# A change to a kernel

A Trainium2 kernel in raw Bass. Each change is traced through the code before it is run; then its result is given, and at the end why.

## The inputs

From the reference program:

~~~python
D_MODEL = 1024
BATCH = 1
SEQ = 512
DEPTH = 2
HEAD_DIM = 64
Q_BLOCK = 128
EPS = 1e-6
NEG_INF = -1e30
A_HEADS = 8
A_PATTERNS = ((128, 1), (512, 4), (2048, 16))
B_HEADS = 4
B_DK = 64
B_DV = 128
B_GATE_RANK = 16
B_GATE_TAU = 16.0
B_CHUNK = 64
C_HEADS = 8
C_KV_HEADS = 2
C_WINDOW = 128
D_HEADS = 8
D_Q_RANK = 384
D_KV_RANK = 256
D_NOPE = 64
D_ROPE = 32
D_V = 64
ROPE_BASE = 10000.0
D_FF = -(-8 * D_MODEL // (3 * 256)) * 256
L0_IN_SIZES = (A_HEADS * HEAD_DIM, A_HEADS * HEAD_DIM, A_HEADS * HEAD_DIM,
               B_HEADS * B_DK, B_HEADS * B_DK, B_HEADS * B_DV, B_HEADS * B_DV, B_GATE_RANK)
L0_IN = sum(L0_IN_SIZES)
L0_MIX = A_HEADS * HEAD_DIM + B_HEADS * B_DV
L1_IN_SIZES = (C_HEADS * HEAD_DIM, C_KV_HEADS * HEAD_DIM, C_KV_HEADS * HEAD_DIM,
               D_Q_RANK, D_KV_RANK, D_ROPE)
L1_IN = sum(L1_IN_SIZES)
L1_MIX = C_HEADS * HEAD_DIM + D_HEADS * D_V
N_EVEN = (DEPTH + 1) // 2
N_ODD = DEPTH // 2
GRID_W = 64
CTX_LEN = 256
N_MIXERS = 2
def setup_inputs(seed=0):
    out = dict(first_inputs(seed))
    for name, value in second_inputs(seed + 1).items():
        if name != "x":
            out[name + "_2"] = value
    return out
def setup_inputs(seed=0):
    import zlib
    import numpy as np
    out = dict(_drawn_inputs(seed))
    spreads = {}
    factors = {'norm_ffn_post': 3.097,
     'gla_norm': 3.304,
     'mla_q_norm': 8.0,
     'mla_kv_norm': 7.469,
     'ctx_2': 2.899,
     'c_ctx_2': 3.631,
     'norm1_g_2': 2.757,
     'norm2_g_2': 3.103,
     'ga_b_in_2': 8.0,
     'ga_ln_g_2': 8.0,
     'ga_ln_b_2': 8.0,
     'ga_b_s_2': 5.233,
     'ga_b_out_2': 8.0,
     'rw_w1_2': 8.0,
     'rw_w2_2': 8.0,
     'rw_a0_2': 3.274,
     'rw_a1_2': 6.447,
     'rw_a2_2': 6.36,
     'rw_k_k_2': 172.128,
     'rw_k_a_2': 2.945,
     'rw_ln_g_2': 6.78,
     'rw_ln_b_2': 62.059,
     'moe_b_grp_2': 8.0,
     'moe_b_exp_2': 8.0,
     'swa_sinks': 24.155}
    for name, (base, spread) in spreads.items():
        noise = np.random.default_rng([zlib.crc32(name.encode()), seed]).standard_normal(out[name].shape)
        drawn = base * np.exp(spread * noise) if base else spread * noise
        out[name] = jnp.asarray(drawn.astype(out[name].dtype))
    for name, factor in factors.items():
        out[name] = (out[name] * factor).astype(out[name].dtype)
    return out
~~~

## The kernel

This version passes the check below. Parts that the changes do not touch are left out, as marked.

~~~python
import math
from contextlib import ExitStack
import numpy as np
import concourse.bass as bass
from concourse import mybir
F32 = mybir.dt.float32
F32R = mybir.dt.float32r
I32 = mybir.dt.int32
ACT = mybir.ActivationFunctionType
ALU = mybir.AluOpType
AX = mybir.AxisListType
P = 128
D = 1024
SEQ = 512
CTX = 256
ALL = SEQ + CTX
KD = D // P
NT = SEQ // P
NA = ALL // P
BANK = 512
EPS = 1e-6
class Stage:
# ... lines 23 to 29 left out
    def sb(self, name, shape, dt=F32):
        return self.stack.enter_context(self.nc.sbuf_tensor(f"{self.name}_{name}", shape, dt))
    def ps(self, name, shape, dt=F32):
        return self.stack.enter_context(self.nc.psum_tensor(f"{self.name}_{name}", shape, dt))
# ... lines 34 to 65 left out
def project(nc, name, hT, n_tok, jobs, const=None, parts=None, mix=None):
# ... lines 67 to 187 left out
        self.tiles = [mem.enter_context(nc.sbuf_tensor(f"{name}_w{b}", [P, width], F32, **sides)) for b in range(ring)]
# ... lines 189 to 192 left out
def project_split(nc, name, S, idle, hT, n_tok, jobs, parts=None, aside=None, fetch=None, shift=None, ring=4, ahead=None, stored=None):
    RAW = len(ahead.tiles) if ahead else ring
    with Stage(nc, name) as st:
        KT = jobs[0]["w"].shape[0] // P
        w = ahead.tiles if ahead else [st.sb(f"w{b}", [P, BANK]) for b in range(RAW)]
        w_hi, w_lo = ([st.sb(f"w_{n}{u}", [P, BANK], F32R) for u in range(2)] for n in ("hi", "lo"))
        x_hi, x_lo = ([st.sb(f"x_{n}{u}", [P, hT.shape[2]], F32R) for u in range(2)] for n in ("hi", "lo"))
# ... lines 200 to 356 left out
        ps = ps[:, 0:columns or ps.shape[1]]
# ... lines 358 to 361 left out
def norm_transpose(nc, name, S, tiles, hT, cols=None, rows=None, h_dram=None, scaled=True, lo=None):
    T = len(tiles)
# ... lines 364 to 515 left out
def even_mixer(nc, name, S, qka, qkb, vrt, gT, bias, wg, brow, tri, normt, hT, following):
# ... lines 517 to 523 left out
    with Stage(nc, name) as st:
# ... lines 525 to 530 left out
        cum, mid, last = st.sb("cum", [P, SEQ]), st.sb("mid", [P, SEQ]), st.sb("last", [P, SEQ])
# ... lines 532 to 559 left out
        with st.block() as block:
# ... lines 561 to 715 left out
            def _(dve):
# ... lines 717 to 724 left out
                def invert(n):
                    dve.wait_ge(exp_ready, 2 * n + 2)
                    nc.vector.reciprocal(rden[:, n, :], den[:, n, :]).then_inc(den_turned, 1)
# ... lines 728 to 736 left out
                invert(0)
                dve.wait_ge(z_biased, 2)
                nc.vector.tensor_scalar(low[:], z[:], 0.0, 1.0 / 16, ALU.min, ALU.mult).then_inc(low_made, 1)
                for m in range(SLOTS):
# ... lines 741 to 746 left out
                    if u == 0 and x + 1 < UNITS:
                        invert(x + 1)
# ... lines 749 to 817 left out
class FirstUnit:
    def __init__(self, nc, name, mem, w_gate_up):
        self.nc, self.source = nc, w_gate_up[0:1].rearrange("a p g k f -> (a p) g k f")
        self.w = mem.enter_context(nc.sbuf_tensor(name + "_w", [P, 2, KD, P], F32, side="right"))
        self.hi, self.lo = (mem.enter_context(nc.sbuf_tensor(f"{name}_w_{n}0", [P, 2, KD, P], F32R, side="right")) for n in ("hi", "lo"))
# ... lines 823 to 825 left out
    def split_high(self, act):
        act.wait_ge(self.loaded, 16)
        for g in range(2):
            self.nc.scalar.activation(self.hi[:, g], self.w[:, g], ACT.Copy).then_inc(self.hi_made, 1)
    def split_low(self, pool):
        for g in range(2):
            pool.wait_ge(self.hi_made, g + 1)
            self.nc.gpsimd.tensor_tensor(self.lo[:, g], self.w[:, g], self.hi[:, g], ALU.subtract)
def swiglu_up(nc, name, S, first, h_hi, h_lo, w_gate_up, guT, ada_w, ada_b, gcol, cols, mods, rows, rows_stored, spare, following):
# ... lines 835 to 842 left out
    with Stage(nc, name) as st:
        w = first.w
        w_hi, w_lo = [first.hi, st.sb("w_hi1", [P, 2, KD, P], F32R)], [first.lo, st.sb("w_lo1", [P, 2, KD, P], F32R)]
        sg = [st.sb(f"gate{u}", [P, SEQ]) for u in range(2)]
        acc = st.sb("ada", [P, 2, AC])
        acc_hi, acc_lo = (st.sb(f"ada_{n}", [P, 2, AC], F32R) for n in ("hi", "lo"))
# ... lines 849 to 862 left out
        AHEAD = 2
        with st.block() as block:
# ... lines 865 to 908 left out
            def _(pe):
                pe.sem_inc(up_ready, AHEAD)
                def unit(s, u):
                    pe.wait_ge(multiplied, s - 1 + AHEAD)
# ... lines 913 to 952 left out
            def _(act):
                act.sem_inc(hi_made, 2)
                def split(s, u):
                    act.wait_ge(loaded, 16 * s + 16)
                    act.wait_ge(up_ready, s - 1 + AHEAD)
                    for g in range(2):
                        nc.scalar.activation(w_hi[u][:, g], w[:, g], ACT.Copy).then_inc(hi_made, 1)
                def gate(s, u):
                    act.wait_ge(gate_ready, s + 1)
                    act.wait_ge(multiplied, s - 1 + AHEAD)
# ... lines 963 to 986 left out
            def _(dve):
                dve.sem_inc(multiplied, AHEAD)
# ... lines 989 to 1012 left out
                def multiply(s, u):
                    dve.wait_ge(gated, s + 1)
                    dve.wait_ge(up_ready, s + 1 + AHEAD)
# ... lines 1016 to 1053 left out
def odd_mixer(nc, name, S, qkc, vq, kvr, w_uq, w_ukv, bias, sink_rows, causal, ropeF, ropeT, q_gain, kv_gain, hT, following):
# ... lines 1055 to 1059 left out
    TURN, KPE, QN, KN, X0, X1, V = range(7)
# ... lines 1061 to 1064 left out
    with Stage(nc, name) as st:
# ... lines 1066 to 1101 left out
        with st.block() as block:
# ... lines 1103 to 1238 left out
            def _(dve):
# ... lines 1240 to 1251 left out
                def invert(n):
                    dve.wait_ge(exp_ready, 2 * n + 2)
                    nc.vector.reciprocal(rden[:, n, :], den[:, n, :]).then_inc(den_turned, 1)
# ... lines 1255 to 1261 left out
                invert(0)
                for m in range(SLOTS):
# ... lines 1264 to 1270 left out
                    if u == 0 and x + 1 < UNITS:
                        invert(x + 1)
# ... lines 1273 to 1331 left out
def project_bridge(nc, name, S, hT, w, post_row, x_tiles, dest=None, gain_row=None, lo=None, first=None, late=None, cols=None, ctx=(), ctx_rows=None, ahead=None, following=None):
# ... lines 1333 to 1335 left out
    T = len(x_tiles)
    with Stage(nc, name) as st:
        raw = ahead.tiles if ahead else [st.sb(f"w{b}", [P, D]) for b in range(RAW)]
        w_hi, w_lo = ([st.sb(f"w_{n}{u}", [P, D], F32R) for u in range(RING)] for n in ("hi", "lo"))
        x_hi, x_lo = ([st.sb(f"x_{n}{u}", [P, SEQ], F32R) for u in range(RING)] for n in ("hi", "lo"))
# ... lines 1341 to 1361 left out
        def place(x, t, h):
            return x[:, 4 * h:4 * h + 4, t * P:(t + 1) * P]
        with st.block() as block:
# ... lines 1365 to 1442 left out
            def _(act):
                squares, rsteps, squares2, rsteps2 = Chain(act, squared), Chain(act, rstd_step), Chain(act, squared2), Chain(act, rstd2_step)
                def move(t):
                    for h in range(2) if lo is not None else (0,):
                        act.wait_ge(turned, 2 * t + h + 1)
                        if cols is None:
                            nc.scalar.activation(place(dest, t, h), turned_bank(t, h), ACT.Copy).then_inc(act_moved, 1)
                        else:
                            move_columns(t, cols, t * P).then_inc(act_moved, 1)
# ... lines 1452 to 1476 left out
                for t in range(T):
# ... lines 1478 to 1486 left out
                    if t:
                        move(t - 1)
# ... lines 1489 to 1496 left out
                if dest is not None:
                    move(T - 1)
            @block.vector
            def _(dve):
                gains = Chain(dve, gained)
                def move(t):
                    for h in range(2) if lo is not None else (1,):
                        if lo is not None:
                            dve.wait_ge(act_moved, 2 * t + h + 1)
                            nc.vector.tensor_tensor(place(lo, t, h), turned_bank(t, h), place(dest, t, h), ALU.subtract).then_inc(dve_moved, 1)
                        else:
                            dve.wait_ge(turned, 2 * t + h + 1)
                            if cols is None:
                                nc.vector.tensor_copy(place(dest, t, h), turned_bank(t, h)).then_inc(dve_moved, 1)
                            else:
                                move_columns(t, cols, t * P).then_inc(dve_moved, 1)
# ... lines 1513 to 1529 left out
                for t in range(T):
# ... lines 1531 to 1538 left out
                    if t:
                        move(t - 1)
# ... lines 1541 to 1549 left out
                if dest is not None:
                    move(T - 1)
# ... lines 1552 to 1554 left out
def start(nc, name, S, early, later, cond, x_tiles, x_rows, hT, gain, following):
    T = len(x_tiles)
    with Stage(nc, name) as st:
# ... lines 1558 to 1563 left out
        with st.block() as block:
# ... lines 1565 to 1573 left out
            def _(act):
# ... lines 1575 to 1582 left out
                def invert(t):
                    act.wait_ge(x_loaded[t], 16)
                    steps.step(nc.scalar.activation(junk[:], x_tiles[t], ACT.Square, accum_out=ss[:, t:t + 1]))
                    steps.step(nc.scalar.activation(ln_ms[:, t:t + 1], ss[:, t:t + 1], ACT.Ln, scale=1.0 / D, bias=S.eps6[:, 0:1]))
                    nc.scalar.activation(rstd[:, t:t + 1], ln_ms[:, t:t + 1], ACT.Exp, scale=-0.5).then_inc(rstd_made, 1)
                def move(t):
                    act.wait_ge(turned, 2 * t + 1)
                    for d in range(4):
                        nc.scalar.activation(hT[:, d, t * P:(t + 1) * P], banks[2 * t][:, d, :], ACT.Identity, scale=gain[:, d:d + 1])
                invert(0)
                for t in range(T):
                    if t + 1 < T:
                        invert(t + 1)
                    move(t)
            @block.vector
            def _(dve):
# ... lines 1599 to 1601 left out
                def move(t):
                    dve.wait_ge(turned, 2 * t + 2)
                    for d in range(4):
                        nc.vector.tensor_scalar(hT[:, 4 + d, t * P:(t + 1) * P], banks[2 * t + 1][:, d, :], gain[:, 4 + d:5 + d], None, ALU.mult)
                normal(0)
                for t in range(T):
                    if t + 1 < T:
                        normal(t + 1)
                    move(t)
# ... lines 1611 to 1620 left out
def first_block(nc, S, a, x_tiles, c_tiles, hT_all, mods, first_rows, after):
    hT = hT_all[:, :, 0:SEQ]
    c = {}
    at = 0
# ... lines 1625 to 1628 left out
    with ExitStack() as mem:
        def sb(n, shape):
            return mem.enter_context(nc.sbuf_tensor(n, shape, F32))
# ... lines 1632 to 1649 left out
    with ExitStack() as mem:
        with mo_memory, ExitStack() as pair:
            hi, lo = (pair.enter_context(nc.sbuf_tensor(f"f0_h_{n}", [P, KD, SEQ], F32R, side="right")) for n in ("hi", "lo"))
            first = FirstUnit(nc, "f0u", pair, a["ffn_w_gate_up"][0])
            project_bridge(nc, "mo0", S, hT, a["ab_w_out"], a["norm_mix_post"][0], x_tiles, hi, a["norm_ffn_pre"][0], lo, first=first, ahead=mo_rows)
# ... lines 1655 to 1657 left out
            swiglu_up(nc, "f0u", S, first, hi, lo, a["ffn_w_gate_up"][0], guT, a["ada_w_2"][0], a["ada_b_2"][0],
# ... lines 1659 to 1663 left out
    with ExitStack() as mem:
        def sb(n, shape):
            return mem.enter_context(nc.sbuf_tensor(n, shape, F32))
# ... lines 1667 to 1684 left out
    with ExitStack() as mem:
        with mo_memory, ExitStack() as pair:
            hi, lo = (pair.enter_context(nc.sbuf_tensor(f"f1_h_{n}", [P, KD, SEQ], F32R, side="right")) for n in ("hi", "lo"))
            first = FirstUnit(nc, "f1u", pair, a["ffn_w_gate_up"][1])
            project_bridge(nc, "mo1", S, hT, a["cd_w_out"], a["norm_mix_post"][1], x_tiles, hi, a["norm_ffn_pre"][1], lo, first=first, ahead=mo_rows)
# ... lines 1690 to 1692 left out
            swiglu_up(nc, "f1u", S, first, hi, lo, a["ffn_w_gate_up"][1], guT, a["ada_w_2"][1], a["ada_b_2"][1],
                      S.rw_norm1, S.mod_cols[1], mods[1], rows, rows_stored, hT, down_rows)
        S.gmi_memory, S.gmi_rows = after, RowsAhead(nc, "gmi_rows", after, a["ga_w_in_2"][:, 0:BANK], 3, "right")
# ... lines 1696 to 1723 left out
E_GROUPS, E_PER, N_EXP, HID = 4, 8, 32, 512
# ... lines 1725 to 1729 left out
def gate_project(nc, name, S, uT, v, stats, ln_cols, ws, offset, ws_loaded, w_out, tiles, streams, gate_rows, R, H):
    gain, shift = ln_cols
    T, G = len(tiles), 3
# ... lines 1733 to 1738 left out
    with Stage(nc, name) as st:
        raw = [st.sb(f"w{b}", [P, BANK]) for b in range(RAW)]
        w_hi, w_lo = ([st.sb(f"w_{n}{u}", [P, D], F32R) for u in range(RING)] for n in ("hi", "lo"))
        x_hi, x_lo = ([st.sb(f"x_{n}{u}", [P, W], F32R) for u in range(RING)] for n in ("hi", "lo"))
# ... lines 1743 to 1775 left out
        with st.block() as block:
# ... lines 1777 to 1901 left out
            def _(act):
# ... lines 1903 to 1907 left out
                def invert(t):
                    act.wait_ge(residual_made, t + 1)
                    squares.step(nc.scalar.activation(xn[t], tiles[t], ACT.Square, accum_out=ss[:, t:t + 1]))
                    squares.step(nc.scalar.activation(ln_ms[:, t:t + 1], ss[:, t:t + 1], ACT.Ln, scale=1.0 / D, bias=S.eps6[:, 0:1]))
                    nc.scalar.activation(rstd[:, t:t + 1], ln_ms[:, t:t + 1], ACT.Exp, scale=-0.5).then_inc(rstd_made, 1)
                def move(t, h, bank):
                    act.wait_ge(turned, 2 * t + h + 1)
                    if h == 0 and 0 < t < G:
                        act.wait_ge(logit_done, t)
                    nc.scalar.activation(xT_of(t)[:, 4 * h:4 * h + 4, :], bank[:].rearrange("p (d n) -> p d n", d=4), ACT.Copy).then_inc(copied, 1)
# ... lines 1918 to 1925 left out
                for s in range(N):
# ... lines 1927 to 1935 left out
                    for t in range(G):
                        if s == KT + 2 + 4 * t:
                            invert(t)
                        if s == KT + 5 + 4 * t:
                            move(t, 0, banks[TURN])
                        if s == KT + 6 + 4 * t:
                            move(t, 1, banks[TURN])
                invert(G)
                for t in range(G, T):
                    if t + 1 < T:
                        invert(t + 1)
                    for h in range(2):
                        move(t, h, banks[2 * (t - G) + h])
# ... lines 1949 to 2036 left out
def route(nc, name, S, H, T, spill_pairs, prefill):
# ... lines 2038 to 2040 left out
    with Stage(nc, name) as st:
# ... lines 2042 to 2045 left out
        rank4, rank8, before, tokens, evens, steps_of, base, spill = (H.consts[n] for n in ("rank4", "rank8", "before", "tokens", "evens", "steps", "base", "spill"))
# ... lines 2047 to 2053 left out
        diff, ediff, den, share = sb("diff", [P, T]), sb("ediff", [P, T]), sb("den", [P, T]), sb("share", [P, T])
        E = [sb(f"E{n}", [P, T, 4, 8]) for n in range(2)]
        both, ahead = sb("both", [P, T, N_EXP]), sb("ahead", [P, T + 1, N_EXP])
        over = sb("over", [P, N_EXP, M])
        counts, blocks, ends, starts = sb("counts", [P, N_EXP]), sb("blocks", [P, N_EXP]), sb("ends", [P, N_EXP]), sb("starts", [P, N_EXP])
        place, late, picked = sb("place", [P, T, N_EXP]), sb("late", [P, T, N_EXP]), sb("picked", [P, T, N_EXP])
# ... lines 2060 to 2076 left out
        with st.block() as block:
# ... lines 2078 to 2083 left out
            def _(pool):
# ... lines 2085 to 2087 left out
                for n in range(2):
                    for w in range(H.streams):
                        of = slice(0, min(NT, T)) if w == 0 else slice(NT, T)
                        width = of.stop - of.start
                        share = weight[:, n, of].rearrange("p (t o) -> p t o", o=1).broadcast_to([P, width, n_pairs])
                        nc.gpsimd.tensor_tensor(in_slot[:, n, of, 1 + w], in_pair[:, n, of], share, ALU.mult).then_inc(shares_made, 1)
# ... lines 2094 to 2113 left out
            def _(dve):
# ... lines 2115 to 2164 left out
                c.mark(V.tensor_tensor(place[:], p_pos[:], table_row(base[:], N_EXP), ALU.add))
                c.step(V.scalar_tensor_tensor(out=late[:], in0=p_pos[:], scalar=float(UNIT), in1=table_row(starts[:], N_EXP), op0=ALU.is_ge, op1=ALU.mult))
                c.step(V.tensor_tensor(place[:], place[:], late[:], ALU.add))
                for n in range(2):
                    c.step(V.tensor_tensor(picked[:], place[:], E[n][:].rearrange("p t g e -> p t (g e)"), ALU.mult))
# ... lines 2170 to 2206 left out
        at = 0
# ... lines 2208 to 2245 left out
    T = len(tiles)
# ... lines 2247 to 2318 left out
class LastShares:
    def __init__(self, nc, name, mem, T):
        def sb(n, shape, dt):
            return mem.enter_context(nc.sbuf_tensor(f"{name}_{n}", shape, dt))
        self.place = sb("place", [P, T * P], F32R)
        self.hi, self.lo = sb("y_hi", [P, D], F32R), sb("y_lo", [P, D], F32R)
SHARES = {4: (0, 2, 2, 1, 2, 1), 6: (1, 3, 3, 2, 2, 1)}
def experts_run(nc, name, S, spill_pairs, H, w_gu, w_d, tiles, gate_rows, token_row, spare, last, ring, slot_loaded, late, last_row, ahead):
    KH = HID // P
    GU = KD // 2
    T, G = len(tiles), len(gate_rows)
# ... lines 2330 to 2337 left out
    with Stage(nc, name) as st:
# ... lines 2339 to 2357 left out
        y_scaled, y_hi_made, y_lo_made, scattered, shares_added = (st.sem(n) for n in ("y_scaled", "y_hi_made", "y_lo_made", "scattered", "shares_added"))
# ... lines 2359 to 2365 left out
        def share_of(k):
            return k % T, cols[k // T], k // T
        with st.block() as block:
# ... lines 2369 to 2422 left out
            def _(pe):
# ... lines 2424 to 2430 left out
                def scatter(i, point):
                    for k in range(first_share[point], first_share[point + 1]):
                        t, c, h = share_of(k)
                        if k == 0:
                            pe.wait_ge(place_made, i + 1)
                            pe.wait_ge(y_scaled, 2 * i + 2)
                        if t == 0:
                            pe.wait_ge(y_lo_made, 2 * i + h + 1)
                        if 3 <= k < ASIDE:
                            pe.wait_ge(shares_added, B * i + B + k - 2)
                        at = slice(t * P, (t + 1) * P)
                        nc.tensor.matmul(share_bank(k)[:], last.place[:, at], last.hi[:, c], start=True, stop=False)
                        nc.tensor.matmul(share_bank(k)[:], last.place[:, at], last.lo[:, c], start=False, stop=True).then_inc(scattered, 1)
                def weights(s, half, second):
                    place = ahead.of(s, half) if second else None
                    return ring[:, s, half] if place is None else place[0]
# ... lines 2447 to 2455 left out
                def pair(i, first=False, second=False):
# ... lines 2457 to 2459 left out
                    if not first:
                        pe.wait_ge(shares_added, B * i + B)
                    for s in range(GU):
# ... lines 2463 to 2470 left out
                        if s < GU - 1 and not first:
                            scatter(i, s)
                    pe.wait_ge(gathered, 16 * i + 32)
                    turn_x()
                    if not first:
                        scatter(i, GU - 1)
                        scatter(i, GU)
# ... lines 2478 to 2481 left out
                    if not first:
                        scatter(i, GU + 1)
                    pe.wait_ge(a_copied, i + 1)
                    if not first:
                        pe.wait_ge(shares_added, B * i + B + ASIDE)
# ... lines 2487 to 2495 left out
                pe.sem_inc(scattered, B)
# ... lines 2497 to 2506 left out
            def _(act):
                spilled = spilled_pairs(act)
                def copy_x():
                    nc.scalar.activation(xT[:, 0:4, :], p_x[0][:], ACT.Copy).then_inc(x_copied[0], 1)
                def pair(i):
                    act.wait_ge(slot_used, RING * i + GU)
                    act.wait_ge(gated, i + 1)
                    nc.scalar.activation(sg[:], p_g[:], ACT.Silu).then_inc(silu_ready, 1)
                    act.wait_ge(a_turned, i + 1)
                    nc.scalar.activation(aT[:], p_a[:], ACT.Copy).then_inc(a_copied, 1)
                    act.wait_ge(x_turned, 2 * i + 3)
                    copy_x()
                    for h, c in enumerate(cols):
                        act.wait_ge(y_scaled, 2 * i + h + 3)
                        nc.scalar.activation(last.hi[:, c], yg[:, c], ACT.Copy).then_inc(y_hi_made, 1)
                act.wait_ge(x_turned, 1)
                copy_x()
                with act.Fori(0, BASE_PAIRS) as i:
                    pair(i)
                with act.Fori(0, spill_pairs) as j:
                    with act.If(j < spilled):
                        pair(j + BASE_PAIRS)
            @block.vector
            def _(dve):
                V = nc.vector
                spilled = spilled_pairs(dve)
                def copy_x():
                    V.tensor_copy(xT[:, 4:8, :], p_x[1][:]).then_inc(x_copied[1], 1)
                def add_shares(i, point):
                    for k in range(first_share[point], first_share[point + 1]):
                        t, c, _ = share_of(k)
                        dve.wait_ge(scattered, B * i + k + 1)
                        V.tensor_tensor(tiles[t][:, c], tiles[t][:, c], share_bank(k)[:], ALU.add).then_inc(shares_added, 1)
                def next_rows(i):
                    V.tensor_copy(rows[:], H.table[:, bass.ds(i + 1, 1)]).then_inc(rows_ready, 1)
                def pair(i, first=False):
                    next_rows(i)
                    if not first:
                        dve.wait_ge(shares_added, B * i + B)
                        for s in range(GU - 1):
                            add_shares(i, s)
                    dve.wait_ge(silu_ready, i + 1)
                    dve.wait_ge(slot_used, RING * i + GU)
                    V.tensor_tensor(act_in[:], sg[:], p_u[:], ALU.mult).then_inc(gated, 1)
                    if not first:
                        add_shares(i, GU - 1)
                        add_shares(i, GU)
                        add_shares(i, GU + 1)
                    dve.wait_ge(x_turned, 2 * i + 4)
                    copy_x()
                    if first:
                        dve.wait_ge(rows_loaded, 16 * n_rows)
                    V.tensor_copy(here[:], H.slots[:, :, bass.ds(i, 1)]).then_inc(here_read, 1)
                    dve.wait_ge(here_read, i + 1)
                    V.tensor_scalar(last.place[:], iota, here[:, 0, :], None, ALU.is_equal).then_inc(place_made, 1)
                    ins = V.tensor_scalar(grow, gates[0], here[:, 1, :], None, ALU.mult)
                    if G > 1:
                        ins.then_inc(grow_step, 1)
                        dve.wait_ge(grow_step, i + 1)
                        ins = V.scalar_tensor_tensor(out=grow, in0=gates[1], scalar=here[:, 2, :], in1=grow, op0=ALU.mult, op1=ALU.add)
                    ins.then_inc(grow_made, 1)
                    dve.wait_ge(grow_made, i + 1)
                    dve.wait_ge(slot_used, RING * i + RING)
                    for h, c in enumerate(cols):
                        V.tensor_tensor(yg[:, c], p_y[h][:], grow[:, c], ALU.mult).then_inc(y_scaled, 1)
                    for h, c in enumerate(cols):
                        dve.wait_ge(y_scaled, 2 * i + h + 3)
                        dve.wait_ge(y_hi_made, 2 * i + h + 1)
                        V.tensor_tensor(last.lo[:, c], yg[:, c], last.hi[:, c], ALU.subtract).then_inc(y_lo_made, 1)
                dve.sem_inc(gated, 1)
                dve.sem_inc(shares_added, 2 * B)
                dve.sem_inc(place_made, 1)
                dve.sem_inc(y_lo_made, 2)
                dve.sem_inc(y_scaled, 2)
                dve.wait_ge(x_turned, 2)
                copy_x()
                pair(0, first=True)
                with dve.Fori(1, BASE_PAIRS) as i:
                    pair(i)
                with dve.Fori(0, spill_pairs) as j:
                    with dve.If(j < spilled):
# ... lines 2588 to 2604 stand in the diff
            @block.sync
            def _(sp):
                if following:
                    following.load(sp)
                if hT is None:
                    for t in range(T):
                        sp.wait_ge(scaled, t + 1)
                        sp.dma_start(out[t * P:(t + 1) * P, :], tiles[t][0]).then_inc(stored, 16)
                    sp.wait_ge(stored, 16 * T)
            @block.scalar
            def _(act):
                steps = Chain(act, act_step)
                def invert(t):
                    act.wait_ge(shares_added, 2 * t + 2)
                    steps.step(nc.scalar.activation(junk[:], tiles[t][0], ACT.Square, accum_out=ss[:, t:t + 1]))
                    steps.step(nc.scalar.activation(ln_ms[:, t:t + 1], ss[:, t:t + 1], ACT.Ln, scale=1.0 / D, bias=S.eps6[:, 0:1]))
                    nc.scalar.activation(rstd[:, t:t + 1], ln_ms[:, t:t + 1], ACT.Exp, scale=-0.5).then_inc(rstd_made, 1)
# ... lines 2622 to 2644 stand in the diff
                    if hT is None:
                        V.scalar_tensor_tensor(out=tiles[t][0], in0=tiles[t][0], scalar=rstd[:, t:t + 1], in1=gain, op0=ALU.mult, op1=ALU.mult).then_inc(scaled, 1)
                    else:
                        if t >= 2:
                            dve.wait_ge(turned, t - 1)
                        V.tensor_scalar(diag[t % 2][:], S.ident[:], rstd[:, t:t + 1], None, ALU.mult).then_inc(diagonal_made, 1)
# ... lines 2651 to 2677 stand in the diff
                        pe.wait_ge(act_moved, t - TURNS + 1)
                        pe.wait_ge(dve_moved, t - TURNS + 1)
                    for d in range(KD):
# ... lines 2681 to 2691 stand in the diff
            "before": (i[:, None] < i[None, :]).astype(np.float32),
            "evens": np.tile(np.arange(0, 2 * max(SPILL_PAIRS), 2, dtype=np.float32), (P, 1)),
            "unit_steps": np.tile(np.arange(UNIT, 2 * NA * UNIT, UNIT, dtype=np.float32), (P, 1)),
            "unit_base": np.tile(np.arange(0, N_EXP * UNIT, UNIT, dtype=np.float32), (P, 1)),
            "unit_spill": np.tile(UNIT * (N_EXP - 1 - np.arange(N_EXP, dtype=np.float32)), (P, 1)),
            "token_row": np.arange(NA * P, dtype=np.float32),
            "token_ids": (np.arange(NA)[None, :] * P + i[:, None]).astype(np.float32)}
SECOND_COLS = (("norm1_g_2", 2 * KD), ("ga_b_in_2_u", W_GMLP // P), ("ga_ln_g_2", GROUPS), ("ga_ln_b_2", GROUPS))
class Routing:
    def __init__(self, nc, name, mem, a, T, streams, spill_pairs):
        def sb(n, shape, dt=F32):
            return mem.enter_context(nc.sbuf_tensor(f"{name}_{n}", shape, dt))
        n_pairs = BASE_PAIRS + spill_pairs
        self.h = dram(nc, name + "_h", [T * P, D])
        self.h_stored = nc.alloc_semaphore(name + "_h_stored")
        self.weight = sb("weight", [P, 2, T])
        self.streams = streams
        self.slots = sb("slots", [P, 1 + streams, n_pairs])
        self.consts, self.loads = {}, []
        for n, (w, src, dt) in route_consts(a, T, spill_pairs).items():
            self.consts[n] = sb(n, [P, w], dt)
            self.loads.append((self.consts[n][:], src))
        self.table, self.rows, self.spilled = sb("table", [P, n_pairs + 1], I32), sb("first_rows", [P, 1], I32), sb("spilled", [1, 2 * spill_pairs + 1], I32)
        self.logits = sb("logits", [P, T, 36])
EARLY_SLOTS = (5, 4)
class ExtraSlots:
    def __init__(self, places, loaded):
        self.places, self.loaded = places, loaded
    def of(self, s, half):
        for n, (slot, side, tile) in enumerate(self.places):
            if (slot, side) == (s, half):
                return tile, self.loaded[n]
        return None
def moe(nc, name, S, a, layer, streams, R, H, sum_sq, gate_rows, spare, finish, last_row=None):
    tiles = [(t, w) for ts, w in streams for t in ts]
    T = len(tiles)
    spill_pairs = SPILL_PAIRS[layer]
    assert 2 * spill_pairs >= 2 * T * P // UNIT - 1
    w_gu, w_d = a["moe_w_gu_2"][layer], a["moe_w_down_2"][layer]
    slot_loaded = S.ring_sems[layer]
    GU = KD // 2
    with ExitStack() as shares:
        last = LastShares(nc, name + "_last", shares, T)
        with nc.sbuf_tensor(f"{name}_ring", [P, RING, 2, 2, D], F32) as ring, nc.sbuf_tensor(f"{name}_extra", [P, 2, 2, D], F32) as extra:
            first = [(ring[:, s, half], slot_source(s, half, w_gu, w_d), slot_loaded[s]) for s in range(RING) for half in range(2)]
            ahead = ExtraSlots([(0, 0, extra[:, 0]), (0, 1, extra[:, 1]), (1, 0, spare[-1].rearrange("p (k f) -> p k f", k=2))], [nc.alloc_semaphore(f"{name}_extra_loaded{n}") for n in range(3)])
            second = [(dst, slot_source(s, 2 + half, w_gu, w_d), done) for (s, half, dst), done in zip(ahead.places, ahead.loaded)]
            early, late = first[0:2 * EARLY_SLOTS[layer]], first[2 * EARLY_SLOTS[layer]:] + second
            with ExitStack() as mem:
                if sum_sq is not None:
                    xn = [mem.enter_context(nc.sbuf_tensor(f"{name}_xn{t}", [P, D], F32)) for t in range(T)]
                    moe_front(nc, name + "f", S, [t for t, _ in tiles], [w for _, w in tiles], R, sum_sq, xn, H.h, H.h_stored, H.logits, H.loads, early)
                    early = []
                route(nc, name + "r", S, H, T, spill_pairs, early)
            S.gathered = S.pool_sems[layer][0]
            experts_run(nc, name + "e", S, spill_pairs, H, w_gu, w_d, [t for t, _ in tiles], gate_rows, a["token_row"][0:T * P], spare, last, ring, slot_loaded, late, last_row, ahead)
        finish(last)
class MixerTables:
    def __init__(self, tables, late, late_loaded, step, added):
        self.tables, self.late, self.late_loaded, self.step, self.added = tables, late, late_loaded, step, added
    def load(self, sp, t):
        self.tables.load(sp, t)
        if t == self.step:
            sp.wait_ge(self.added, NA)
            sp.dma_start(*self.late).then_inc(self.late_loaded, 16)
    def loaded(self, sp):
        self.tables.loaded(sp)
        sp.wait_ge(self.late_loaded, 16)
def gmlp(nc, S, a, x_tiles, c_tiles, hT, mods, R, H):
    tiles = x_tiles + c_tiles
    with ExitStack() as mem:
        def sb(n, shape):
            return mem.enter_context(nc.sbuf_tensor("gm_" + n, shape, F32))
        uT, v = sb("uT", [P, GROUPS, ALL]), sb("v", [P, NA, W_GMLP])
        stats = sb("stats", [P, NA, W_GMLP // BANK, 6])
        gate_rows = [mods[w, 2 * D:3 * D].partition_broadcast(P) for w in range(2)]
        ws, offset = sb("w_s", [P, GROUPS, P]), sb("offset", [P, GROUPS, P])
        bias_u = S.second_cols[:, 2 * KD:2 * KD + W_GMLP // P]
        with ExitStack() as mem2:
            brow = mem2.enter_context(nc.sbuf_tensor("gm_brow", [P, W_GMLP], F32))
# ... lines 2772 to 2818 left out
    S.rp_memory = ExitStack()
    S.rp_rows = RowsAhead(nc, "rp2_rows", S.rp_memory, a["rw_wk_2"][:, 0:BANK], 4, "right")
# ... lines 2821 to 2850 left out
HEADS, HK = 16, 64
# ... lines 2852 to 2859 left out
        self.nc, self.hT, self.xx = nc, hT, xx
    def shift(self, steps, k):
        hT, xx, C, V = self.hT, self.xx, CTX, self.nc.vector
# ... lines 2863 to 2891 left out
class FirstHead:
    def __init__(self, nc, name, mem, a, kF, rF, sgF, aF):
        def sb(n, shape):
            return mem.enter_context(nc.sbuf_tensor(f"{name}_{n}", shape, F32, side="right"))
# ... lines 2896 to 2910 left out
def rwkv_scan(nc, name, S, a, kF, rF, sgF, aF, vS, y, bonus_rows, wo, last, ahead_of):
# ... lines 2912 to 2924 left out
    with Stage(nc, name) as st:
# ... lines 2926 to 2944 left out
        T = sb("T", [P, STEPS, CH])
# ... lines 2946 to 2953 left out
        bank = [st.ps(f"bank{n}", [P, BANK]) for n in range(8)]
# ... lines 2955 to 2969 left out
        lo, hi = slice(0, HK), slice(HK, P)
# ... lines 2971 to 2988 left out
        with st.block() as block:
            @block.sync
            def _(sp):
# ... lines 2992 to 2994 left out
                def load_v(h):
                    for z, rows in ((0, lo), (1, hi)):
# ... lines 2997 to 3148 left out
            def _(dve):
# ... lines 3150 to 3217 left out
                def body(h, walk, ahead):
# ... lines 3219 to 3254 left out
                    def add_bonus():
                        dve.wait_ge(v_loaded[u], (h // 2) * 32 + 32)
                        dve.wait_ge(s["bon_read"], h + 1)
                        for rows, v in ((lo, vs[u][lo, CSTEPS::2, :]), (hi, vs[u][hi, CSTEPS:, :][:, ::-1, :][:, 1::2, :])):
# ... lines 3259 to 3291 left out
            def _(pe):
                def mmul(out, lhsT, rhs, start=True, stop=True):
                    for r in (lo, hi):
                        mm = nc.tensor.matmul(out[r], lhsT[r], rhs[r], start=start, stop=stop, skip_group_check=True)
                    return mm
                def side(n):
                    return (lo, hi)[n % 2]
                def to_rows(i, lhsT, rhs, start=False, stop=False):
                    for r, n in ((lo, i), (hi, lat - 1 - i)):
                        mm = nc.tensor.matmul(y_psum[side(n), n // 2 * HK:n // 2 * HK + HK], lhsT[r], rhs[r], start=start, stop=stop, skip_group_check=True)
                    return mm
                def turned(out, src, diagonal):
                    for r in (lo, hi):
# ... lines 3305 to 3349 left out
                def body(h, walk, ahead):
# ... lines 3351 to 3359 left out
                    def bonus(crossed):
# ... lines 3361 to 3368 left out
                        for m in range(NT):
                            for r, n in ((lo, 2 * m + crossed), (hi, 2 * m + 1 - crossed)):
# ... lines 3371 to 3471 left out
        at = 0
# ... lines 3473 to 3486 left out
def walk_finish(nc, name, S, a, walk, y, bonus, gate, wo, x_tiles, mods, R, H):
    halves = [slice(0, BANK), slice(BANK, D)]
    lat = SEQ // CH
    lo, hi = slice(0, HK), slice(HK, P)
    EARLY = D - P
    early, last = slice(0, EARLY), slice(EARLY, D)
    NE, LAST = EARLY // HK, HEADS - 1
    K7 = NT
    TURNS = [(0, 0), (0, 1), (1, 0), (1, 1), (2, 0), (2, 1), (K7, 0), (3, 0), (3, 1)]
    with Stage(nc, name) as st:
        gain, row = st.sb("gain", [P, D]), st.sb("row", [P, D])
        g = [st.sb(f"gate{u}", [P, EARLY]) for u in range(2)]
        w_hi, w_lo = ([st.sb(f"w_{n}{k}", [P, D], F32R) for k in range(KD)] for n in ("hi", "lo"))
# ... lines 3500 to 3505 left out
        x_hi, x_lo = ([st.sb(f"x_{n}{u}", [P, KD - 1, P], F32R) for u in range(2)] for n in ("hi", "lo"))
        x7_hi, x7_lo = (st.sb(f"x7_{n}", [P, NT, P], F32R) for n in ("hi", "lo"))
        sq_last = squares_of[0][:, 0:NT * P].rearrange("p (t c) -> p t c", c=P)
        g_last = x7_hi[:].bitcast(F32)
        bank = [st.ps(f"bank{n}", [P, BANK]) for n in range(8)]
# ... lines 3511 to 3536 left out
        def order(t, h):
            return TURNS.index((t, h)) + 1
        with st.block() as block:
# ... lines 3540 to 3566 left out
            def _(pe):
                def mmul(out, lhsT, rhs, start=True, stop=True):
                    for r in (lo, hi):
                        mm = nc.tensor.matmul(out[r], lhsT[r], rhs[r], start=start, stop=stop, skip_group_check=True)
                    return mm
                def to_rows(i, lhsT, rhs, start=False, stop=False):
                    for r, n in ((lo, i), (hi, lat - 1 - i)):
                        mm = nc.tensor.matmul(y_psum[(lo, hi)[n % 2], n // 2 * HK:n // 2 * HK + HK], lhsT[r], rhs[r], start=start, stop=stop, skip_group_check=True)
# ... lines 3575 to 3685 left out
            def _(act):
# ... lines 3687 to 3702 left out
                def invert(t):
                    u = t % 2
                    act.wait_ge(var_made, t + 1)
                    A(ln_var[u][:], var[u][:], ACT.Ln, scale=1.0 / HK, bias=S.eps[:, 2:3]).then_inc(ln_made, 1)
                    act.wait_ge(ln_made, t + 1)
                    A(rstd[u][:], ln_var[u][:], ACT.Exp, scale=-0.5).then_inc(rstd_made, 1)
# ... lines 3709 to 3735 left out
                ASIDE = {1: (square, 0), 2: (square, 1), 3: (invert, 0), 8: (square, 2), 9: (invert, 1)}
# ... lines 3737 to 3754 left out
                invert(2)
# ... lines 3756 to 3759 left out
                invert(3)
# ... lines 3761 to 3869 left out
        self.tiles = {n: memory.enter_context(nc.sbuf_tensor(f"rg_first_{n}", [P, KD, w], F32)) for n, w in (("w", P), ("a", P), ("g", self.RANK))}
        self.tiles_loaded = nc.alloc_semaphore("rg_first_loaded")
        self.sources = {"w": a["rw_w1_2"], "a": a["rw_a1_2"], "g": a["rw_g1_2"]}
        self.at = at
# ... lines 3874 to 3879 left out
def rwkv_gates(nc, name, S, a, hT, xx, c, sgF, aF, gate, ahead, pending, first_head, keys_stored, lent):
# ... lines 3881 to 3885 left out
    with Stage(nc, name) as st:
# ... lines 3887 to 3901 left out
        lo, hi = slice(0, HK), slice(HK, P)
# ... lines 3903 to 3909 left out
        with st.block() as block:
# ... lines 3911 to 3984 left out
            def _(pe):
# ... lines 3986 to 4004 left out
                for s, (kind, d, z) in enumerate(slots):
# ... lines 4006 to 4018 left out
                    elif z == 0:
                        free(s)
                        free(s + 1)
                        for o in (slice(0, CTX), slice(CTX, ALL)):
                            for u, r in enumerate((lo, hi)):
# ... lines 4024 to 4028 left out
def rwkv(nc, S, a, x_tiles, c_tiles, hT, mods, mem, take_rows):
    c = {}
    at = 0
# ... lines 4032 to 4037 left out
    wo = [dram(nc, f"rw_wo_{n}", [D, D]) for n in ("hi", "lo")]
# ... lines 4039 to 4123 left out
def network(nc, a, out):
    Stage.zeroed = []
    S = Shared()
    with ExitStack() as mem:
        def sb(n, shape):
            return mem.enter_context(nc.sbuf_tensor(n, shape, F32))
        S.ring_sems = [[nc.alloc_semaphore(f"slot_loaded{l}{n}") for n in range(RING)] for l in range(2)]
        S.pool_sems = [[nc.alloc_semaphore(f"pool_dma{l}{n}") for n in range(1)] for l in range(2)]
        S.ident, S.ones, S.eps = sb("identity", [P, P]), sb("ones", [P, P]), sb("epsilons", [P, 4])
        S.eps6 = S.eps[:, 0:1]
        S.first_cols, S.second_cols, S.rw_cols = sb("first_columns", [P, 37]), sb("second_columns", [P, 64]), sb("rwkv_columns", [P, 88])
        mod_cols = sb("mod_columns", [P, 2, 4, KD])
        S.mod_cols = [[(mod_cols[:, l, 0], mod_cols[:, l, 1]), (mod_cols[:, l, 2], mod_cols[:, l, 3])] for l in range(2)]
        S.cond = sb("condition", [P, KD, 2])
        S.rw_norm1 = S.rw_cols[:, 10 * KD:11 * KD]
# ... lines 4139 to 4143 left out
        def take_hT():
            taken.append(1)
            return hT_mem.enter_context(nc.sbuf_tensor(f"hT{len(taken)}", [P, KD, ALL], F32))
        def take(n, shape):
            return hT_mem.enter_context(nc.sbuf_tensor(n, shape, F32))
        hT = take_hT()
        S.take, S.take_hT, S.free_hT = take, take_hT, hT_mem.close
# ... lines 4151 to 4159 left out
        S.xc = xc
# ... lines 4161 to 4179 left out
~~~

## The check

Each version is built for the chip and then run in the instruction-level simulator with its race detector on. The run must end, and the outputs must be finite and agree with the reference within bounds. A version can fail by a data race, a semaphore race, a deadlock, NaN or inf, wrong values, a read of memory that it has not written, or a refusal by the build. The simulator fills memory that was never written with NaN and refuses most reads of bytes that still belong to an earlier tile.

## Change 1, to the kernel above

~~~diff
--- before.py
+++ after.py
@@ -2588,17 +2588,20 @@
                         pair(j + BASE_PAIRS)
 def finish_norm(nc, name, S, tiles, last, hT=None, gain=None, out=None, following=None):
     T = len(tiles)
-    TURNS = 3
+    TURNS, AHEAD = 2, 2
+    BY_ACT = 3
     cols = (slice(0, BANK), slice(BANK, D))
     with Stage(nc, name) as st:
         junk = st.sb("squares", [P, D])
         diag = [st.sb(f"rstd_diagonal{u}", [P, P]) for u in range(2)]
         ss, ln_ms, rstd = st.sb("sum_sq", [P, T]), st.sb("ln_ms", [P, T]), st.sb("rstd", [P, T])
-        share = [st.ps(f"share{u}", [P, BANK]) for u in range(2)]
+        share = [st.ps(f"share{u}", [P, BANK]) for u in range(2 * AHEAD)]
         banks = [st.ps(f"bank{b}", [P, 4, P]) for b in range(2 * TURNS)]
         scattered, shares_added = st.sem("scattered"), st.sem("shares_added")
         act_step, rstd_made, diagonal_made, turned, act_moved, dve_moved = (st.sem(n) for n in ("act_step", "rstd_made", "diagonal_made", "turned", "act_moved", "dve_moved"))
         scaled, stored = st.sem("scaled"), st.sem("stored")
+        def share_of(t, h):
+            return share[2 * (t % AHEAD) + h]
         def bank(t, d):
             return banks[2 * (t % TURNS) + d // 4][:, d % 4, :]
         with st.block() as block:
@@ -2622,23 +2625,23 @@
                 def move(t):
                     _, (gain_col, shift_col), at = tiles[t]
                     act.wait_ge(turned, t + 1)
-                    for d in range(4):
+                    for d in range(BY_ACT):
                         ins = nc.scalar.activation(hT[:, d, at:at + P], bank(t, d), ACT.Identity, scale=gain_col[:, d:d + 1], bias=shift_col[:, d:d + 1])
                     ins.then_inc(act_moved, 1)
                 nc.scalar.preload_act_table_set("natural_log_exp_and_others")
+                invert(0)
                 for t in range(T):
-                    invert(t)
-                    if hT is not None and t:
-                        move(t - 1)
-                if hT is not None:
-                    move(T - 1)
+                    if t + 1 < T:
+                        invert(t + 1)
+                    if hT is not None:
+                        move(t)
             @block.vector
             def _(dve):
                 V = nc.vector
                 def add(t):
                     for h, c in enumerate(cols):
                         dve.wait_ge(scattered, 2 * t + h + 1)
-                        V.tensor_tensor(tiles[t][0][:, c], tiles[t][0][:, c], share[h][:], ALU.add).then_inc(shares_added, 1)
+                        V.tensor_tensor(tiles[t][0][:, c], tiles[t][0][:, c], share_of(t, h)[:], ALU.add).then_inc(shares_added, 1)
                 def finish(t):
                     dve.wait_ge(rstd_made, t + 1)
                     dve.wait_ge(shares_added, 2 * t + 2)
@@ -2651,27 +2654,28 @@
                 def move(t):
                     _, (gain_col, shift_col), at = tiles[t]
                     dve.wait_ge(turned, t + 1)
-                    for d in range(4, 8):
+                    for d in range(BY_ACT, KD):
                         ins = V.tensor_scalar(hT[:, d, at:at + P], bank(t, d), gain_col[:, d:d + 1], shift_col[:, d:d + 1], ALU.mult, ALU.add)
                     ins.then_inc(dve_moved, 1)
                 add(0)
+                add(1)
+                finish(0)
                 for t in range(T):
                     if t + 1 < T:
-                        add(t + 1)
-                    finish(t)
-                    if hT is not None and t:
-                        move(t - 1)
-                if hT is not None:
-                    move(T - 1)
+                        finish(t + 1)
+                    if t + AHEAD < T:
+                        add(t + AHEAD)
+                    if hT is not None:
+                        move(t)
             @block.tensor
             def _(pe):
                 def scatter(t):
                     for h, c in enumerate(cols):
-                        if t:
-                            pe.wait_ge(shares_added, 2 * t + h - 1)
+                        if t >= AHEAD:
+                            pe.wait_ge(shares_added, 2 * (t - AHEAD) + h + 1)
                         at = slice(t * P, (t + 1) * P)
-                        nc.tensor.matmul(share[h][:], last.place[:, at], last.hi[:, c], start=True, stop=False)
-                        nc.tensor.matmul(share[h][:], last.place[:, at], last.lo[:, c], start=False, stop=True).then_inc(scattered, 1)
+                        nc.tensor.matmul(share_of(t, h)[:], last.place[:, at], last.hi[:, c], start=True, stop=False)
+                        nc.tensor.matmul(share_of(t, h)[:], last.place[:, at], last.lo[:, c], start=False, stop=True).then_inc(scattered, 1)
                 def turn(t):
                     pe.wait_ge(diagonal_made, t + 1)
                     if t >= TURNS:
@@ -2681,11 +2685,12 @@
                         mm = nc.tensor.matmul(bank(t, d), tiles[t][0][:, d * P:(d + 1) * P], diag[t % 2][:], start=True, stop=True)
                     mm.then_inc(turned, 1)
                 scatter(0)
+                scatter(1)
                 for t in range(T):
-                    if t + 1 < T:
-                        scatter(t + 1)
                     if hT is not None:
                         turn(t)
+                    if t + AHEAD < T:
+                        scatter(t + AHEAD)
 def route_tables():
     i = np.arange(P)
     return {"rank8": np.tile(np.arange(8, 0, -1, dtype=np.float32), (P, 1)),
~~~

### Trace

1. The diff, hunk by hunk.
 - `TURNS` goes from 3 to 2, and `AHEAD = 2` and `BY_ACT = 3` are new.
 - `share` grows from 2 to 4 PSUM tensors, `banks` shrinks from 6 to 4, and `share_of(t, h)` is new.
 - ScalarE's `move` covers d = 0..2 instead of 0..3. Its loop becomes `invert(0)`, then `invert(t + 1)`, `move(t)`.
 - VectorE's `add` reads `share_of(t, h)`, and its `move` covers d = 3..7. Its order becomes add 0, add 1, finish 0, then finish t+1, add t+2, move t.
 - TensorE's `scatter` uses `share_of` and waits for the share two tiles back. Its order becomes scatter 0, scatter 1, then turn t, scatter t+2.

2. PSUM space. A share is [P, 512] fp32, 2048 bytes per partition, one bank. A `banks` tensor is [P, 4, P] fp32, also 2048 bytes. Before the change there were 2 + 6 = 8 banks; after it there are 4 + 4 = 8. The total is the same and fills PSUM exactly. SBUF tensors are untouched.

3. Does the share ring reuse a slot too early? Tile 0 uses share 0 and 1, tile 1 uses 2 and 3, tile 2 uses 0 and 1 again. `scatter(2)` waits for `2 * (t - AHEAD) + h + 1`, which is 1 for h = 0 and 2 for h = 1. `add(0)` makes exactly those increments, one per half, after reading that share. For t = 5 the waits are 7 and 8, made by add(3), which read shares 2 and 3, the slots of tile 5. VectorE alone increments `shares_added`, in order of t and h. The ring is sound.

4. Are the first reads of the shares ordered? `add(t)` waits for `scattered` at 2t + h + 1. TensorE increments once per half, on the `stop=True` matmul, still in order of t and h. add(1) waits for 3 and 4, met by scatter(1) issued before the loop. Each group opens with `start=True` in a bank of its own, so no other group's written-bits are cleared.

5. Can the three queues deadlock with hT present and T = 6?
 - VectorE runs add 0 and add 1, so `shares_added` reaches 4. ScalarE's invert 0 needs 2 and invert 1 needs 4, both met without a move before them.
 - finish(0) needs `rstd_made` 1, and raises `diagonal_made` to 1. TensorE's turn(0) then runs, then scatter(2).
 - finish(1) needs `rstd_made` 2, which is met. add(2) needs `scattered` 5 and 6, from scatter(2). move(0) needs `turned` 1.
 - At t = 1, finish(2) needs `rstd_made` 3. ScalarE's invert(2) follows its move(0), which needs only `turned` 1, and needs `shares_added` 6, already given by add(2). add(3) needs scatter(3), which follows turn(1), which needs `diagonal_made` 2 from finish(1).
 - turn(2) needs `diagonal_made` 3 and both moved counts at 1. VectorE's move(0) precedes finish(2), so no cycle forms.
 - At t = 4, finish(5) follows add(5), done at t = 3. At t = 5 only move(5) remains.
 Every wait is met by something earlier, so there is no deadlock.

6. With `hT is None`, no turns or moves run. TensorE's scatter(2) waits only for add(0). VectorE's finish(t+1) waits for an invert whose adds came earlier: add(3) at t = 1 precedes finish(3) at t = 2. `scaled` rises in order of t for the stores. This path closes.

7. Is a diagonal overwritten while TensorE reads it? finish(t) waits for `turned` at t − 1 when t ≥ 2. finish(2) therefore waits for turn(0), the last reader of `diag[0]`; finish(3) waits for turn(1). The diagonals are protected. turn(t) reads `tiles[t]` after `diagonal_made`, which follows the `shares_added` wait at 2t + 2, so the tile is final.

8. Does turn(t) overwrite a transposed tile that is still being read? With TURNS = 2, turn(2) writes banks 0 and 1, used by tile 0. It waits for `act_moved` and `dve_moved` at 1. Each increment sits on the last instruction of that engine's move, and engine queues are FIFO. Turn 3 likewise waits for 2. TensorE writes are separated from both readers.

9. What do the two readers share? `bank(t, d)` returns `banks[2 * (t % TURNS) + d // 4][:, d % 4, :]`. For even t, d = 0, 1, 2 and 3 all lie in `banks[0]`, and d = 4..7 lie in `banks[1]`. Before the change ScalarE took d = 0..3 and VectorE d = 4..7, so each engine had a bank to itself. Now ScalarE takes 0..2 while VectorE's first column block, d = 3, is in ScalarE's bank. For odd t the same holds in `banks[2]`. The columns are disjoint (0..383 and 384..511), but both read all 128 partitions.

10. Does anything order those two reads? ScalarE's move waits for `turned` at t + 1; VectorE's move waits for the same value. Neither waits for the other's moved count before reading. At t = 5 neither engine has an invert, finish or add in front, so both wait on `turned` 6 and start at once: ScalarE on d = 0 and VectorE on d = 3, in `banks[2]`. At t = 4, finish(5) waits for invert(5), after which ScalarE goes to move(4) and VectorE, after one small multiply, to its own. Overlap is the ordinary case.

11. Is a pair of reads in one bank a fault? The Trainium skill's page "PSUM — Partial Sum Buffer" says that two different engines on one bank and quadrant at once raise `PSUM_COLLISION`, ScalarE-read with VectorE-read included, even on disjoint columns, and that colliding reads return wrong data. The hardware does not arbitrate. Raw Bass adds no serialisation here. The visible moves elsewhere keep the engines apart: `start` gives them `banks[2 * t]` and `banks[2 * t + 1]`, and `project_bridge` with `lo` makes VectorE wait for `act_moved`.

12. Are operands legal elsewhere? The d = 3 move on VectorE has one PSUM input, [P, 1] scalars from `gain_col` and `shift_col`, and an SBUF output `hT[:, 3, ...]`. Outputs are disjoint between engines and cover d = 0..7. Adjacent inverts already occurred at t = 0 and 1 before the change, with `Chain` steps between their instructions; the body of `Chain` is left out.

13. Weighing. The rings, counts and queue orders close. The remaining fault is the unordered ScalarE and VectorE reads of one PSUM bank created by `BY_ACT = 3`, certain to meet at t = 5. The doubt is whether the detector flags two reads. The forecast is a PSUM bank conflict, reported as a race.

Verdict before the run: it fails with a data race (chance of passing: 39 in 100).

### Result

The version failed with a data race.

~~~text
PsumBankConflict: PSUM bank conflict (core 0): DVE READ(moe0c_bank0) and the earlier Activation READ(moe0c_bank0) both use PSUM bank 4, partitions 0-31, and nothing orders them: the earlier instruction is Activation instruction #1174 and engine DVE is only synchronized with Activation instructions through #1171.
Prior Instruction I-16101 : ACT Activation out=[dt.float32@hT1_set+1792:[[6144, 128], [1, 128]]] in=[dt.float32@moe0c_bank0_set+256:[[512, 128], [1, 128]], dt.float32@mod_columns_set+42:[[64, 128], [1, 1]], dt.float32@mod_columns_set+34:[[64, 128], [1, 1]], 0] func=ActivationFunctionType.Identity  update:S[moe0c_act_moved]++1
Current Instruction I-16167 : DVE TensorScalarPtr wait:S[moe0c_turned]>=1 out=[dt.float32@hT1_set+2560:[[6144, 128], [1, 128]]] in=[dt.float32@moe0c_bank0_set+384:[[512, 128], [1, 128]], dt.float32@mod_columns_set+35:[[64, 128], [1, 1]], dt.float32@mod_columns_set+43:[[64, 128], [1, 1]]] op0=AluOpType.mult reverse0=False op1=AluOpType.add reverse1=False apply_transpose=False is_tensor_scalar_addr=False is_scalar_tensor_tensor=False is_tensor_tensor_scan=False negate_second_output=False 
~~~

## Trying a fix

Steps 9 to 11 found it. In the message, bank 4 is `moe0c_bank0`: Activation's read at +256 is d = 2, DVE's at +384 is d = 3. DVE waits for `turned` 1 only; its d = 3 read needs `act_moved` at t + 1.

~~~diff
--- before.py
+++ after.py
@@ -2655,5 +2655,7 @@
                     _, (gain_col, shift_col), at = tiles[t]
                     dve.wait_ge(turned, t + 1)
-                    for d in range(BY_ACT, KD):
+                    for d in reversed(range(BY_ACT, KD)):
+                        if d == KD // 2 - 1:
+                            dve.wait_ge(act_moved, t + 1)
                         ins = V.tensor_scalar(hT[:, d, at:at + P], bank(t, d), gain_col[:, d:d + 1], shift_col[:, d:d + 1], ALU.mult, ALU.add)
                     ins.then_inc(dve_moved, 1)
~~~

VectorE reads d = 7 to 4 from its own bank, then waits until ScalarE's d = 2 read has ended. `dve_moved` now rides on d = 3, the last read. No cycle forms: ScalarE's move(t) needs `turned` t + 1 and invert(t + 1), whose adds precede VectorE's move(t). The next reuse of the bank waits for both counts. No space changes. A second fault behind the first is the remaining risk. Chance of passing: 90 in 100.

The patched version passed the check.

The run confirms that the wait orders the reported pair and that no second failure was hidden behind it under the check; the patched version was not run on a chip. The patch cures the fault: the `act_moved` wait covers the whole of ScalarE's move before VectorE enters that bank. It keeps `BY_ACT = 3` and gives up the overlap of d = 3 with ScalarE's reads. Dividing the columns four and four would also serve, without that split.

## Why change 1 failed

The rule comes from the message and from the Trainium skill's PSUM page: two different engines on one bank and quadrant at once collide, two reads included, even on disjoint columns. Before the change, `range(4)` and `range(4, 8)` gave each engine its own bank.

On a chip, reads that overlap would do harm: that page measured ScalarE-read with VectorE-read raising `PSUM_COLLISION`, with colliding readers mostly getting wrong data. This kernel was not run on one.

The trace in hindsight. Steps 9 to 11 decided it: one bank for d = 0..3, no wait between the two moves, and a rule that counts reads.

Step 10's "start at once" and step 13's "certain to meet at t = 5" claim too much. `turn(5)` waits for `dve_moved` at 4, which is move(3), so VectorE may still be in move(4) when `turned` reaches 6. Step 10's "Overlap is the ordinary case" is not supported either: at t = 0 to 3 VectorE's add(t + 2), which needs the scatter(t + 2) that TensorE issues after turn(t), stands before its move(t), while ScalarE's move(t) has no such wait. The reported pair is at t = 0; the missing order, not a timed meeting, is what is certain.

The result settles the doubt "whether the detector flags two reads": it does. Step 12 leaves the body of `Chain` open, and nothing rests on it.

To carry over. When work on PSUM tiles is redivided between engines, map every index that each engine takes to its bank and quadrant; if two engines meet in one, even as readers of different columns, look for a wait that orders them.
